# A change to a kernel

A Trainium2 kernel in raw Bass. Each change is traced through the code before it is run; then its result is given, and at the end why.

## The inputs

From the reference program:

~~~python
D_MODEL = 1024
BATCH = 1
SEQ = 512
DEPTH = 1
N_META = 16
CHUNK = 64
N_PAD = CHUNK - N_META
GLA_HEADS = 4
GLA_DK = 128
GLA_DV = 256
GLA_KEY = GLA_HEADS * GLA_DK
GLA_VAL = GLA_HEADS * GLA_DV
GATE_RANK = 16
GATE_TAU = 16.0
SSM_WIDTH = D_MODEL
SSM_GROUP = 16
SSM_GROUPS = SSM_WIDTH // SSM_GROUP
SSM_STATE = 64
D_FF = 4 * D_MODEL
EPS = 1e-6
Q_END = GLA_KEY
K_END = Q_END + GLA_KEY
V_END = K_END + GLA_VAL
R_END = V_END + GLA_VAL
A_END = R_END + GATE_RANK
U_END = A_END + SSM_WIDTH
G1_END = U_END + D_MODEL
IN_WIDTH = G1_END + D_MODEL
N_HEADS = 8
QK_NOPE_DIM = 64
QK_ROPE_DIM = 32
V_HEAD_DIM = 64
Q_LORA_RANK = 384
KV_LORA_RANK = 256
ROPE_BASE = 10000.0
Q_BLOCK = 128
QK_DIM = QK_NOPE_DIM + QK_ROPE_DIM
ATTN_WIDTH = N_HEADS * V_HEAD_DIM
CONV_CHANNELS = 512
CONV_KERNEL = 31
N_GROUPS = 4
EXPERTS_PER_GROUP = 8
TOP_K_IN_GROUP = 2
D_EXPERT = 128
IN_COLS = Q_LORA_RANK + KV_LORA_RANK + QK_ROPE_DIM + 2 * CONV_CHANNELS + 2 * D_MODEL
def setup_inputs(seed=0):
    out = dict(first_inputs(seed))
    for name, value in second_inputs(seed + 1).items():
        if name != "x":
            out[name + "_2"] = value
    return out
def setup_inputs(seed=0):
    import zlib
    import numpy as np
    out = dict(_drawn_inputs(seed))
    spreads = {}
    factors = {'a_re': 8.0,
     'b_re': 3.301,
     'b_im': 3.365,
     'c_re': 3.314,
     'c_im': 3.359,
     'b_glu': 4.515,
     'ada_b_2': 5.447,
     'norm1_g_2': 8.0,
     'norm2_g_2': 8.0,
     'q_norm_g_2': 8.0,
     'w_uq_2': 4.716,
     'kv_norm_g_2': 8.0,
     'conv_b_2': 8.0,
     'conv_ln_g_2': 8.0,
     'conv_ln_b_2': 8.0,
     'router_group_b_2': 8.0,
     'router_expert_b_2': 8.0,
     'final_norm_g_2': 2.754}
    for name, (base, spread) in spreads.items():
        noise = np.random.default_rng([zlib.crc32(name.encode()), seed]).standard_normal(out[name].shape)
        drawn = base * np.exp(spread * noise) if base else spread * noise
        out[name] = __import__('jax').numpy.asarray(drawn.astype(out[name].dtype))
    for name, factor in factors.items():
        out[name] = (out[name] * factor).astype(out[name].dtype)
    return out
~~~

## The kernel

This version passes the check below. Parts that the changes do not touch are left out, as marked.

~~~python
from contextlib import ExitStack
import math
import numpy as np
import concourse.bass as bass
from concourse import mybir
F32 = mybir.dt.float32
I32 = mybir.dt.int32
U32 = mybir.dt.uint32
F32R = mybir.dt.float32r
BF16 = mybir.dt.bfloat16
ALU = mybir.AluOpType
ACT = mybir.ActivationFunctionType
AX = mybir.AxisListType.X
EPS = 1e-6
NT = 528
RING = 3
# ... lines 17 to 36 left out
PLAN = ([("k", i) for i in range(2)] + [("v", i) for i in range(4)] + [("q", i) for i in range(2)]
# ... lines 38 to 68 left out
UNIT = {p: n for n, p in enumerate(PLAN)}
# ... lines 70 to 82 left out
    def sig(self, *names):
        self.n += 1
        for name in names:
            self.table[name] = (self.sem, self.n)
        return self.sem, 1
    def own(self):
        return self.sem, self.n
    def end(self, *name):
        self.table[name] = (self.sem, self.n)
    def wait_ge(self, sem, value):
        if value > self.met.get(sem.name, 0):
            self.g.wait_ge(sem, value)
            self.met[sem.name] = value
class Banks:
    def __init__(self, banks):
        self.banks, self.place = banks, {}
# ... lines 99 to 103 left out
        before = self.tenant.get(i)
# ... lines 105 to 113 left out
    def at(self, *tile):
        return self.banks[self.place[tile]][:, :]
def program(nc, W, wmoe, mcst, vecs, cst, xT, wal, wgu, bc, rw, posr, posc, xslot, yslot, prep, bbar, ushuf, yshuf, kpad, out):
    ctx = ExitStack()
    with ctx:
        MUL, ADD, SUB, MAX = ALU.mult, ALU.add, ALU.subtract, ALU.max
        def semaphore(name):
# ... lines 121 to 128 left out
        weights_stored = [semaphore(f"weights_out_stored{i}") for i in range(2)]
        turn_stored = [semaphore(f"turns_stored{i}") for i in range(2)]
# ... lines 131 to 146 left out
        def at(*name):
            if not counted:
                return values.get(name, (pe_done, 0))
            return values[name]
# ... lines 151 to 154 left out
        banks = Banks([ctx.enter_context(nc.psum_tensor(f"bank{i}", [128, 512], F32)) for i in range(8)])
# ... lines 156 to 160 left out
        small = sbt("small", [128, 64])
        base = (nc.sbuf_base + 31) // 32 * 32
        def tile(name, at_, *dims, dt=F32):
            n = math.prod(dims)
            a = nc.alloc_sbuf_tensor_at(name, [128, n], dt, offset=base + 4 * at_)[:, :]
            if len(dims) == 2:
                a = a.rearrange("p (a b) -> p a b", b=dims[1])
            if len(dims) == 3:
                a = a.rearrange("p (a b c) -> p a b c", b=dims[1], c=dims[2])
            return a
        def vec(name):
            o, n = VOFF[name]
            return vt[:, o:o + n]
# ... lines 174 to 183 left out
        K, LA = tile("k", 0, 4, NT), tile("log_a", 2112, 4, NT)
        PW, rho8, P32 = tile("powers", 13312, 9, 2, 32), tile("chunk_modulus", 13888, 32), tile("ssm_small", 14176, 11, 32)
        alow, e1 = tile("a_low", 14528, NT), tile("exp_gate", 16208, 4, NT)
        Q, VV, VM = tile("q", 18320, 4, 512), tile("v", 20368, 4, 1024), tile("v_meta", 24464, 1024)
        U, O = tile("u", 25488, 8, 8, 66), tile("o", 29712, 8, 512)
        ex, QK = tile("decays", 14528, 3, NT), tile("qk", 16112, 4, 512)
        dc, S, SC = tile("chunk_decay", 4288, 2, 9), tile("gla_state", 33808, 8, 256), tile("gla_scores", 35856, 2, 512)
# ... lines 191 to 193 left out
        BC, EB, EA = tile("bc", 27600, 4, 512), tile("phasors", 33808, 9, 2, 32), tile("phasors8", 34384, 9, 2, 32)
# ... lines 195 to 209 stand in the diff
        tr, Zs = tile("turn_products", 21392, 4, 260), tile("turned_states", 22432, 2, 260)
        YA = [tile(f"y_states{z}", 22952 + 512 * z, 8, 64) for z in range(2)]
# ... lines 212 to 218 stand in the diff
        X, nrm, Z = tile("x", 4096, 8, 512), tile("norm_tmp", 8192, 4, 512), tile("z", 10240, 8, 512)
        rs, x2 = nrm[:, 3, :], tile("x_square", 36872, 512)
        rx, z4 = small[:, 16:20], small[:, 20:24]
        rt4, rt5 = small[:, 44:48], small[:, 48:53]
        hh, hl = tile("h_high", 0, 8, 512, dt=F32R), tile("h_low", 14336, 8, 512, dt=F32R)
        fh, fl, adab = tile("f_high", 18432, 16, 512, dt=F32R), tile("f_low", 26624, 16, 512, dt=F32R), tile("ada_sum", 34816, 2048)
# ... lines 225 to 253 left out
        XH = [tile(f"block_high{z}", 2064 + 1024 * z, 8, 128, dt=F32R) for z in range(2)]
        XL = [tile(f"block_low{z}", 4112 + 1024 * z, 8, 128, dt=F32R) for z in range(2)]
        w3 = [tile(f"parts{z}", 22344 + 4096 * z, 2, 2048, dt=F32R) for z in range(2)]
        YS, PD = tile("block_out", 6160, 2, 512), tile("hidden", 7184, 2, 512)
        TH, TL = tile("hidden_high", 8208, 2, 256, dt=F32R), tile("hidden_low", 8720, 2, 256, dt=F32R)
# ... lines 259 to 268 left out
        ar, ai, ls = vec("a_re"), vec("a_im"), vec("log_step")
        lr, li = PW[:, 1, 0, :], PW[:, 1, 1, :]
# ... lines 271 to 277 stand in the diff
        SET_OF = {c: (n, k) for n, cc in enumerate(SETS) for k, c in enumerate(cc)}
# ... lines 279 to 311 left out
        def tensor(g):
            p = Tally(g, pe_done, values)
            banks.begin()
            def fresh(*tile_):
                b, before = banks.take(*tile_)
                if before:
                    p.wait_ge(*at("free", *before))
                return b
            def mm(o, l, r, first, last_):
                return g.matmul(o, l, r, start=first, stop=last_, skip_group_check=True)
            def three(o, wh, wl, xh, xl, first, last_):
# ... lines 323 to 336 stand in the diff
                        if n == 0 and k == 4:
                            p.wait_ge(*at("low_part", 1))
                        for j, tag, xh, xl, b in grown:
                            m = slice(128 * j, 128 * j + 128)
                            t = three(b, wh[:, k, m], wl[:, k, m], xh[:, k, :], xl[:, k, :], k == 0, k == nk - 1)
                            if k == nk - 1:
                                t.then_inc(*p.sig((name, j, tag), ("used", n)))
# ... lines 344 to 347 left out
                    if beside:
                        beside(nk - 1)
                    return
                for j in range(per):
# ... lines 352 to 363 stand in the diff
            idle = fresh("idle")
            def keep_busy(n):
                for _ in range(n):
                    t = mm(idle[:, 0:128], ones, ident, True, True)
# ... lines 368 to 401 left out
            def kernels(cb):
                p.wait_ge(*at("weights_out", cb))
                p.wait_ge(*at("parameters"))
                b = [fresh("kt", cb, e) for e in range(2)]
                for q in range(4):
                    for k in range(2):
                        for e in range(2):
                            r, o = slice(64 * e, 64 * e + 64), 512 * k + 64 * cb + 16 * q
                            t = mm(b[e][32 * q:32 * q + 32, 0:128], BCf[r, o:o + 32], WO[cb % 2][r, k, 144 * q:144 * q + 128], k == 0, k == 1)
                            if q == 3 and k == 1:
                                t.then_inc(*p.sig(("kt", cb, e)))
                banks.close("kt", cb, 0)
                banks.close("kt", cb, 1)
            for half in range(2):
                for kg in range(2):
                    n = UNIT["v", 2 * half + kg]
                    wh, wl = weights(n, 4, 2048)
# ... lines 419 to 426 left out
                    for m in range(4):
                        lo, hi = 16 + 128 * m, 144 + 128 * m
# ... lines 429 to 459 left out
            for h in range(4):
# ... lines 461 to 480 left out
                for n, cc in enumerate(SETS):
                    p.wait_ge(*at("k_meta", h) if n == 0 else at("k_tokens", h))
                    b = fresh("add", h, n)
                    for k, c in enumerate(cc):
                        o = b[:, 256 * k:256 * k + 256]
                        if c == 0:
                            t = mm(o, ksm, VM[:, hv], True, True)
                        else:
                            r = slice(64 * ((c - 1) % 2), 64 * ((c - 1) % 2) + 64)
# ... lines 490 to 502 stand in the diff
                    b = fresh("o", h, k)
                    for i in range(2):
                        m = 2 * k + i
                        o = slice(256 * i, 256 * i + 256)
                        mm(b[:, o], SC[:, z, 128 * m:128 * m + 128], VV[:, m, hv], i == 0, False)
# ... lines 508 to 539 left out
            def across(cb):
# ... lines 541 to 545 left out
                for q in range(4):
                    for k in range(2):
                        for e in range(2):
                            r = slice(64 * e, 64 * e + 64)
                            t = mm(b[e][:, 64 * q:64 * q + 64], d[k][r, q, 1:9, :], x[r, k, q, :], False, k == 1)
# ... lines 551 to 553 left out
                banks.close("across", cb, 1)
# ... lines 555 to 566 stand in the diff
            one_row("zg", 6)
# ... lines 568 to 621 left out
            def in_halves(name, xh, xl, rows, beside, orders=((0, 1), (0, 1))):
                for z in range(2):
                    for i in orders[z]:
                        n = UNIT[name, i]
                        wh, wl = weights(n, 8, 2048)
# ... lines 627 to 640 left out
            for z in range(2):
                for i in range(2, 4):
                    n = UNIT["wo", i]
                    wh, wl = weights(n, 8, 2048)
# ... lines 645 to 658 left out
            def modulation(q):
                b = fresh("ada", q)
                def column(j):
                    t = mm(b[:, j:j + 1], adab[:, 128 * j:128 * j + 128], ones[:, 0:1], True, True)
                    if j == 15:
                        t.then_inc(*p.sig(("ada", q)))
                        banks.close("ada", q)
# ... lines 666 to 672 left out
            column = None
            in_halves("f1", hh, hl, "h_split", wo_second)
            for hf in range(2):
                for i in range(2 - 2 * hf, 16 - 2 * hf):
# ... lines 677 to 688 left out
                    else:
# ... lines 690 to 706 stand in the diff
                    column = None
                    if PLAN[n + 1][0] == "ada" and PLAN[n + 1][1] % 8 == 7:
                        p.wait_ge(*at("ada_sum", PLAN[n + 1][1]))
                        column = modulation(PLAN[n + 1][1] // 8)
# ... lines 711 to 713 left out
            for z in range(2):
                for kg in range(2):
                    n = UNIT["f2", 14 + kg]
                    wh, wl = weights(n, 8, 2048)
                    p.wait_ge(*at("low", n))
                    if (z, kg) == (1, 0):
                        p.wait_ge(*at("ada_sum", 23))
                        column = modulation(2)
# ... lines 722 to 953 left out
# ... lines 954 to 965 stand in the diff
# ... lines 966 to 972 left out
# ... lines 973 to 989 stand in the diff
# ... lines 990 to 1009 left out
        def scalar(g):
            a = Tally(g, act_done, values)
            def high(n):
# ... lines 1013 to 1080 left out
            def v_out(half):
                for m in (4, 0, 1, 2, 3):
# ... lines 1083 to 1085 left out
                    g.activation(o, b, ACT.Copy).then_inc(*a.sig(("free", "v", half, m), ("v_out", half, m)))
            v_out(0)
            for h in range(4):
# ... lines 1089 to 1094 stand in the diff
                g.activation(e1[:, h, :], e1[:, h, :], ACT.Exp, scale=-1.0).then_inc(*a.sig(("gate_exp", h)))
            for h in range(4):
                a.wait_ge(*at("gate_exp", h))
                g.activation(e1[:, h, :], e1[:, h, :], ACT.Ln, bias=1.0).then_inc(*a.sig(("gate_ln", h)))
            next_high("v", 3)
            def kernel_out(cb):
                if cb:
                    a.wait_ge(kpad_stored, 16 * cb)
                else:
                    a.wait_ge(*at("kernel_zero"))
                for e in range(2):
                    a.wait_ge(*at("kt", cb, e))
                    g.activation(KS[:, e, 112:240], banks.at("kt", cb, e)[:, 0:128], ACT.Copy).then_inc(
                        *a.sig(("free", "kt", cb, e), ("kernel_rows", cb)))
            kernel_out(0)
# ... lines 1110 to 1116 stand in the diff
                    a.wait_ge(*at("ot", h - 2, 1))
                g.activation(QK[:, 2 * z, :], ex0, ACT.Exp, scale=sc).then_inc(*a.sig(("q_decayed", h)))
                g.activation(QK[:, 2 * z + 1, :], ex0, ACT.Exp, scale=-sc).then_inc(*a.sig(("k_decayed", h)))
                g.activation(ex2, cs[:, 16:NT], ACT.Exp, scale=sc).then_inc(*a.sig(("q_carried", h)))
                a.wait_ge(*at("out_decay", h))
                g.activation(ex1, ex1, ACT.Exp, scale=sc).then_inc(*a.sig())
                g.activation(dc[:, z, 1:9], chunks(cs[:, 16:NT])[:, :, 63], ACT.Exp, scale=sc).then_inc(*a.sig(("decayed", h)))
# ... lines 1124 to 1146 left out
            def head_squares(h):
                z = h % 2
                for m in range(4):
                    a.wait_ge(*at("o_raw", h, m // 2))
                    a.wait_ge(*a.own())
                    g.activation(unread, OT[z][:, m, :], ACT.Square,
                                 accum_out=ss[:, 4 * z + m:4 * z + m + 1]).then_inc(*a.sig())
                a.wait_ge(*a.own())
                g.activation(ss[:, 4 * z:4 * z + 4], ss[:, 4 * z:4 * z + 4], ACT.Sqrt, scale=1.0 / 256, bias=eps).then_inc(*a.sig(("root", h)))
            def head_scaled(h):
                z = h % 2
                a.wait_ge(*at("inverse", "root", h))
# ... lines 1159 to 1164 stand in the diff
            next_high("q", 1)
            kernel_out(2)
# ... lines 1167 to 1172 left out
            for h in range(4):
# ... lines 1174 to 1179 left out
                g.activation(kst, banks.at("kst", h).rearrange("p (a m) -> p a m", a=4), ACT.Copy).then_inc(*a.sig(("free", "kst", h), ("k_tokens", h)))
# ... lines 1181 to 1185 left out
                if h == 0:
# ... lines 1187 to 1194 stand in the diff
                    u_row(2, u_stored)
                    u_row(3, u_stored)
                else:
                    row_copy("zg", 2 * h - 2, zgt[2 * h - 2])
# ... lines 1199 to 1207 stand in the diff
            def moduli(cb):
                if cb > 1:
                    a.wait_ge(*at("scanned", cb - 2))
                g.activation(RHO[:, cb % 2, :, 1:65], rho8[:, 4 * cb:4 * cb + 4].unsqueeze(2).to_broadcast([128, 4, 64]), ACT.Copy).then_inc(
# ... lines 1212 to 1235 left out
            a.wait_ge(*at("end", "gla", "pe"))
# ... lines 1237 to 1242 stand in the diff
                    moduli(cb + 1)
# ... lines 1244 to 1673 left out
        def low(t, g, n):
            t.wait_ge(*at("high", n))
            hi = split_in(n, 0).bitcast(F32)
            g.tensor_tensor(split_in(n, 1), ringt[:, n % RING, :], hi, SUB).then_inc(*t.sig(("low", n), ("released", n)))
        def low_part(t, g, n, z):
            w = slice(1024 * z, 1024 * z + 1024)
            t.wait_ge(*at("high_part", n, z))
            hi = wst[:, side(n), 0, w].bitcast(F32)
            g.tensor_tensor(wst[:, side(n), 1, w], ringt[:, n % RING, w], hi, SUB).then_inc(*t.sig(("low_part", z)))
        def vector(g):
            v = Tally(g, dve_done, values)
            def next_low(name, i):
                k = ORDER[UNIT[name, i]] + 1
                if k < len(SPL) and SPL[k] not in POOL_LOW:
                    low(v, g, SPL[k])
# ... lines 1689 to 1694 left out
            g.memset(small[:, 40:41], 1.0).then_inc(*v.sig(("one",)))
# ... lines 1696 to 1699 left out
            v.wait_ge(*at("root", "ms"))
# ... lines 1701 to 1706 stand in the diff
            for k in range(9):
                if k < 8:
                    for w, c in (("scale", slice(0, 512)), ("tail", slice(512, NT))):
                        g.scalar_tensor_tensor(out=HT0[:, k, c], in0=HT0[:, k, c], scalar=vec("g_mix_pre")[:, k:k + 1],
# ... lines 1711 to 1758 left out
            def turns(cb):
                z = cb % 2
                if cb > 1:
                    v.wait_ge(turn_stored[z], 16 * (cb // 2))
                gs = slice(4 * cb, 4 * cb + 4)
                xa = [EA[:, :, k, gs].rearrange("p a q -> p q a").unsqueeze(3).to_broadcast([128, 4, 9, 8]) for k in range(2)]
                xb = [EB[:, 0:8, k, gs].rearrange("p b q -> p q b").unsqueeze(2).to_broadcast([128, 4, 9, 8]) for k in range(2)]
                t = [tE[:, k, :].rearrange("p (q a b) -> p q a b", q=4, a=9) for k in range(4)]
                v.wait_ge(*v.own())
                for n, (i, j) in enumerate(((0, 0), (1, 1), (0, 1), (1, 0))):
                    g.tensor_tensor(t[n], xa[i], xb[j], MUL).then_inc(*v.sig())
                v.wait_ge(*v.own())
                o = [TU[z][:, k, :].rearrange("p (q a b) -> p q a b", q=4, a=9) for k in range(2)]
                g.tensor_tensor(o[0], t[0], t[1], SUB).then_inc(*v.sig())
                g.tensor_tensor(o[1], t[2], t[3], ADD).then_inc(*v.sig(("turns", cb)))
# ... lines 1774 to 1789 left out
            def weights_out(cb):
                z = cb % 2
                gs = slice(4 * cb, 4 * cb + 4)
                pw = [PW[:, :, k, gs].rearrange("p j g -> p g j").unsqueeze(3).to_broadcast([128, 4, 9, 16]) for k in range(2)]
                c_r, c_i = [x[:, gs, :].unsqueeze(2).to_broadcast([128, 4, 9, 16]) for x in (cr, ci)]
                t = [tD[:, k, :].rearrange("p (g j h) -> p g j h", g=4, j=9) for k in range(2)]
                if cb == 0:
                    v.wait_ge(bc_landed, 16)
                if cb > 1:
                    v.wait_ge(weights_stored[z], 16 * (cb // 2))
                    v.wait_ge(*at("kt", cb - 2, 1))
                for k, (x, y, sign) in enumerate(((0, 1, 1.0), (1, 0, -1.0))):
                    v.wait_ge(*v.own())
                    g.tensor_tensor(t[0], pw[x], c_r, MUL).then_inc(*v.sig())
                    g.tensor_tensor(t[1], pw[y], c_i, MUL).then_inc(*v.sig())
                    v.wait_ge(*v.own())
                    g.scalar_tensor_tensor(out=WO[z][:, k, :], in0=tD[:, 0, :], scalar=sign, in1=tD[:, 1, :], op0=MUL, op1=SUB).then_inc(
                        *v.sig(("weights_out", cb)))
# ... lines 1808 to 1873 left out
# ... lines 1874 to 1901 stand in the diff
                v.wait_ge(*at("log_gate", h))
# ... lines 1903 to 1912 left out
            def scale(h):
                z = h % 2
                qi, ki = QK[:, 2 * z, :], QK[:, 2 * z + 1, :]
                v.wait_ge(*at("q_decayed", h))
                v.wait_ge(*at("q_out", 3, 0))
                g.tensor_tensor(qi, Q[:, h, :], qi, MUL).then_inc(*v.sig())
                v.wait_ge(*at("k_decayed", h))
                g.tensor_tensor(ki, K[:, h, 16:NT], ki, MUL).then_inc(*v.sig(("k_in", h)))
                v.wait_ge(*at("q_carried", h))
                g.tensor_tensor(Q[:, h, :], Q[:, h, :], ex2, MUL).then_inc(*v.sig())
                v.wait_ge(*at("decayed", h))
                v.wait_ge(*v.own())
                g.tensor_tensor(K[:, h, :], K[:, h, :], ex1, MUL).then_inc(*v.sig(("k_state", h)))
            def head_inverse(h):
# ... lines 1927 to 1941 stand in the diff
# ... lines 1942 to 1946 left out
                for k, (x, y, op) in enumerate(((0, 1, SUB), (1, 0, ADD))):
# ... lines 1948 to 1950 left out
# ... lines 1951 to 1963 stand in the diff
                v.wait_ge(*at("scores_zero"))
                if h > 1:
                    v.wait_ge(*at("out", h - 2))
                for m in range(4):
# ... lines 1968 to 1978 stand in the diff
                for c in range(8):
# ... lines 1980 to 1987 left out
                    else:
# ... lines 1989 to 2003 stand in the diff
# ... lines 2004 to 2018 left out
                g.tensor_tensor(t[2], s[0], e[:, 1], MUL).then_inc(*v.sig(("free", "sx", cb, 0)))
                v.wait_ge(*at("sx", cb, 1))
                g.tensor_tensor(t[1], s[1], e[:, 1], MUL).then_inc(*v.sig())
                g.tensor_tensor(t[3], s[1], e[:, 0], MUL).then_inc(*v.sig(("free", "sx", cb, 1)))
# ... lines 2023 to 2052 left out
            v.wait_ge(*at("end", "gla", "pe"))
# ... lines 2054 to 2060 stand in the diff
                    weights_in(cb + 2)
# ... lines 2062 to 2111 left out
                    g.tensor_tensor(nrm[:, 2, :], nrm[:, 2, :], nrm[:, j % 2, :], ADD).then_inc(*v.sig((name, "added", j), (name, "square", j)))
# ... lines 2113 to 2257 left out
                            g.tensor_tensor(Z[:, j, :], Z[:, j, :], banks.at("f2", 1, j), ADD).then_inc(*v.sig(("free", "f2", 1, j), ("f2_out", j)))
# ... lines 2259 to 2267 left out
                g.tensor_tensor(Z[:, j, TK[z]], Z[:, j, TK[z]], banks.at("f2", 1, j, z)[:, 0:256], ADD).then_inc(
                    *v.sig(("free", "f2", 1, j, z), ("f2_out", j, z)))
# ... lines 2270 to 2594 left out
                g.tensor_tensor(parts[y][:, 1, :], slots[c % NS], parts[y][:, 0, :].bitcast(F32), SUB).then_inc(*v.sig(("part", c)))
# ... lines 2596 to 2601 left out
                    g.tensor_tensor(XL[z][:, k, :], b, XH[z][:, k, :].bitcast(F32), SUB).then_inc(*v.sig(("free", "xt", n, hf), ("xt_split", n, hf)))
# ... lines 2603 to 2615 left out
                g.tensor_tensor(d[:, 0], d[:, 0], gu[:, :, 1, :], MUL).then_inc(*v.sig(("free", "gu", n, pr)))
# ... lines 2617 to 2680 left out
        def gpsimd(g):
            q = Tally(g, pool_done, values)
            def next_low(name, i):
                k = ORDER[UNIT[name, i]] + 1
                if k < len(SPL) and SPL[k] in POOL_LOW:
                    q.wait_ge(*q.own())
                    low(q, g, SPL[k])
# ... lines 2688 to 2704 left out
            def store_turns(cb):
                q.wait_ge(*at("turns", cb))
                g.dma_start(prep[cb][:, 1152:PREP], TU[cb % 2].rearrange("p k x -> p (k x)")).then_inc(turn_stored[cb % 2], 16)
            def store_weights(cb):
                q.wait_ge(*at("weights_out", cb))
                g.dma_start(prep[cb][:, 0:1152], WO[cb % 2].rearrange("p k x -> p (k x)")).then_inc(weights_stored[cb % 2], 16)
            def store_kernels(cb):
# ... lines 2712 to 2715 left out
                q.wait_ge(*q.own())
# ... lines 2717 to 2743 stand in the diff
                store_kernels(cb)
            q.wait_ge(*at("end", "gla", "pe"))
            q.wait_ge(*at("end", "gla", "act"))
            q.wait_ge(*at("end", "gla", "dve"))
# ... lines 2748 to 2812 left out
        def sync(g):
# ... lines 2814 to 2823 left out
            def loads(lo, hi):
                for n in range(lo, min(hi, NU)):
                    load(n)
# ... lines 2827 to 2843 left out
            here = UNIT["u", 2] + RING + 1
            loads(RING + 1, UNIT["zg", 1] + RING)
# ... lines 2846 to 2852 stand in the diff
# ... lines 2853 to 2857 left out
# ... lines 2858 to 2864 stand in the diff
                    s.wait_ge(*at("across", cb - 2, 1))
                g.dma_start(PK[cb % 2], prep[cb]).then_inc(prep_landed[cb % 2], 16)
            def load_kernels(cb):
                if cb > 1:
                    s.wait_ge(*at("within", cb - 2))
                for s_ in range(8):
                    for e in range(2):
                        x = kpad[cb].rearrange("(q x) w -> x q w", q=4)[0:16, :, 240 * e + 112 - 16 * s_:240 * e + 240 - 16 * s_]
                        g.dma_start(TT[cb % 2][16 * s_:16 * s_ + 16, e::2, :], x).then_inc(tt_landed[cb % 2], 16)
# ... lines 2874 to 2881 stand in the diff
# ... lines 2882 to 2937 left out
def lay(w, n):
    K, N = w.shape
# ... lines 2940 to 2962 left out
    own = p[:, None] % 32 == np.arange(16)[None, :]
# ... lines 2964 to 3017 left out
    three = lambda w: w.reshape(-1, 128, w.shape[1]).transpose(1, 0, 2)
# ... lines 3019 to 3039 left out
~~~

## The check

Each version is built for the chip and then run in the instruction-level simulator with its race detector on. The run must end, and the outputs must be finite and agree with the reference within bounds. A version can fail by a data race, a semaphore race, a deadlock, NaN or inf, wrong values, a read of memory that it has not written, or a refusal by the build. The simulator fills memory that was never written with NaN and refuses most reads of bytes that still belong to an earlier tile. The race detector takes semaphore waits and drains, with what follows from them, as order. Queue order serves between TensorE's matmuls and transposes, except in the row-tile case below; on another engine it does not order a compute instruction's write after an earlier compute instruction's read, whatever the distance. It also counts as data races, when nothing orders them, two engines on one PSUM bank and 32-partition quadrant, reads included; two matmuls from different row tiles of one tiling mode into one bank and quadrant; and two Pool instructions in which different Q7 cores both read or both write the same 16 partitions, the cores being counted from each operand's start partition. A wait on an engine's compute instruction covers its earlier compute instructions. Most reads of SBUF or PSUM bytes last written under another tensor's name are refused, padding included.

## Change 1, to the kernel above

~~~diff
--- before.py
+++ after.py
@@ -195,15 +195,15 @@
         tP = tile("products_early", 29712, 1152)
         tE, tD, tB = [tP[:, 0:n].rearrange("p (k x) -> p k x", k=k) for n, k in ((1152, 4), (1152, 2), (1024, 2))]
         WO = [tile(f"weights_out_early{z}", 30864 + 1152 * z, 2, 576) for z in range(2)]
-        TU = [tile(f"turns_early{z}", 34960 + 576 * z, 2, 288) for z in range(2)]
+        TU = [tile(f"turns_early{z}", o, 2, 288) for z, o in enumerate((34960, 33168))]
         BB, RHO = tile("bbar_in", 0, 2, 512), tile("moduli", 4224, 2, 4, 65)
-        TT = [tile(f"toeplitz{z}", o, 8, 128) for z, o in enumerate((19312, 20336))]
+        TT = [tile(f"toeplitz{z}", o, 8, 128) for z, o in enumerate((24464, 20336))]
         KS, skip, own = tile("kernel_rows", 36880, 2, 240), adat[:, 0:16], adat[:, 16:32]
         KD = tile("skip_diagonal", 37360, 2, 16)
         BCf = BC.rearrange("p k x -> p (k x)")
         GT, SX = tile("g_turned", 14944, 2, 512), tile("states", 17136, 2, 256)
         G, tw = tile("g", 18288, 2, 512), tile("products", 13920, 2, 512)
-        zgt = [tile(f"zg_row{j}", o, 512) for j, o in enumerate((2112, 2640, 3168, 1056, 3696, 1584, 23976, 24488))]
+        zgt = [tile(f"zg_row{j}", o, 512) for j, o in enumerate((2112, 2640, 3168, 1056, 3696, 1584, 19312, 19824))]
         zst = [tile(f"zs_row{j}", (17648, 0)[j], 512) for j in range(2)]
         RP = [[tile(f"r_row{j}_{i}", o, 512) for i, o in enumerate(oo)] for j, oo in enumerate(((13920, 14432), (14944, 33808), (0, 512)))]
         US = [tile(f"u_shuffled{z}", 15968 + 528 * z, 8, 66) for z in range(2)]
@@ -212,7 +212,7 @@
         YG = [tile(f"gelu{z}", 34896 + 512 * z, 8, 64) for z in range(2)]
         PK = [tile(f"weights_out{z}", 33808 + PREP * z, PREP) for z in range(2)]
         SZ = tile("mixed", 15552, 8, 512)
-        sgz = [tile(f"sig_zs{z}", o, 512) for z, o in enumerate((19648, 34384, 36896, 36384))]
+        sgz = [tile(f"sig_zs{z}", o, 512) for z, o in enumerate((24448, 34384, 36896, 36384))]
         oh, ol = tile("o_high", 0, 8, 512, dt=F32R), tile("o_low", 29712, 8, 512, dt=F32R)
         gh, gl = tile("g_high", 20160, 8, 512, dt=F32R), tile("g_low", 24960, 8, NT, dt=F32R)[:, :, 0:512]
         mh, ml, gtmp = tile("m_high", 0, 8, 512, dt=F32R), tile("m_low", 29712, 8, 512, dt=F32R), tile("glu_tmp", 13312, 4, 512)
@@ -271,7 +271,7 @@
         br, bi_, cr, ci = [BC[:, k, :].rearrange("p (g h) -> p g h", h=16) for k in range(4)]
         bg, bgl = vec("b_gate"), vec("b_glu")
         ex0, ex1, ex2 = ex[:, 0, 16:NT], ex[:, 1, :], ex[:, 2, 16:NT]
-        ss = small[:, 32:40]
+        ss, nbg = small[:, 32:40], small[:, 8:12]
         HALVES = ((0, 264), (264, NT))
         TK, TC = (slice(0, 256), slice(256, 512)), (slice(0, 2), slice(2, 4))
         SETS = ((0,), (1, 3), (2, 4), (5, 7), (6,))
@@ -323,14 +323,25 @@
                 mm(o, wh, xh, first, False)
                 mm(o, wh, xl, False, False)
                 return mm(o, wl, xh, False, last_)
+            def in_passes(b, n, wh, wl, m, xh, xl, nk, first, last_, beside=None):
+                p.wait_ge(*at("high", n))
+                for k in range(nk):
+                    mm(b, wh[:, k, m], xh[:, k, :], first and k == 0, False)
+                    mm(b, wh[:, k, m], xl[:, k, :], False, False)
+                    if beside:
+                        beside(k)
+                p.wait_ge(*at("low", n))
+                for k in range(nk):
+                    t = mm(b, wl[:, k, m], xh[:, k, :], False, last_ and k == nk - 1)
+                return t
             def weights(n, nk, size):
                 return [split_in(n, z)[:, 0:size].rearrange("p (k m) -> p k m", k=nk) for z in range(2)]
             def linear(name, i, cuts, nk=8, size=2048, each=None, beside=None, after=None):
                 n = UNIT[name, i]
                 wh, wl = weights(n, nk, size)
                 per = size // nk // 128
-                p.wait_ge(*at("low_part", 0) if n == 0 else at("low", n))
                 if each and i == 0:
+                    p.wait_ge(*at("low_part", 0) if n == 0 else at("low", n))
                     grown = [(j, tag, xh, xl, fresh(name, j, tag)[:, 0:xh.shape[2]]) for j in range(per) for tag, xh, xl in cuts]
                     for k in range(nk):
                         p.wait_ge(*at(each, k))
@@ -352,12 +363,8 @@
                     m = slice(128 * j, 128 * j + 128)
                     for tag, xh, xl in cuts:
                         b = fresh(name, per * i + j, tag)[:, 0:xh.shape[2]]
-                        for k in range(nk):
-                            t = three(b, wh[:, k, m], wl[:, k, m], xh[:, k, :], xl[:, k, :], k == 0, k == nk - 1)
-                            if k == nk - 1:
-                                t.then_inc(*p.sig((name, per * i + j, tag), ("used", n)))
-                            if after:
-                                after(nk * j + k)
+                        t = in_passes(b, n, wh, wl, m, xh, xl, nk, True, True, (lambda k: after(nk * j + k)) if after else None)
+                        t.then_inc(*p.sig((name, per * i + j, tag), ("used", n)))
                         banks.close(name, per * i + j, tag)
             halves = [(n, xnh[:, :, lo:hi], xnl[:, :, lo:hi]) for n, (lo, hi) in enumerate(HALVES)]
             xr = [(0, xnh[:, :, 16:NT], xnl[:, :, 16:NT])]
@@ -490,13 +497,14 @@
                             t = mm(o, kst[r, (c - 1) // 2, :], VV[r, (c - 1) // 2, hv], True, True)
                     t.then_inc(*p.sig(("add", h, n), ("added", h)))
                     banks.close("add", h, n)
-                if h in (0, 2):
-                    kernels(5 + h)
+                if h == 3:
+                    kernels(7)
                 if h == 0:
                     linear("u", 1, halves)
-                    kernels(6)
                 else:
                     linear("zg", h - 1, xr, after=lambda c: turn_o(h - 1) if c == 7 else None)
+                if h < 2:
+                    kernels(5 + h)
                 p.wait_ge(*at("masked", h))
                 p.wait_ge(*at("state", h))
                 for k in range(2):
@@ -555,12 +563,10 @@
             def one_row(name, j):
                 n = UNIT[name, j // 2]
                 wh, wl = weights(n, 8, 2048)
-                p.wait_ge(*at("low", n))
                 m = slice(128 * (j % 2), 128 * (j % 2) + 128)
                 for tag, xh, xl in halves if name == "u" else xr:
                     b = fresh(name, j, tag)[:, 0:xh.shape[2]]
-                    for k in range(8):
-                        t = three(b, wh[:, k, m], wl[:, k, m], xh[:, k, :], xl[:, k, :], k == 0, k == 7)
+                    t = in_passes(b, n, wh, wl, m, xh, xl, 8, True, True)
                     t.then_inc(*p.sig((name, j, tag), ("used", n)))
                     banks.close(name, j, tag)
             turn_weights(0)
@@ -690,17 +696,13 @@
                         c, kg = (i - 8) // 2, (i - 8) % 2
                         n = UNIT["f2", 8 * hf + i - 8]
                         wh, wl = weights(n, 8, 2048)
-                        p.wait_ge(*at("low", n))
                         p.wait_ge(*at("f_split", 16 * hf + 8 * kg + 7))
                         for j in range(2):
                             b = fresh("f2", hf, 2 * c + j) if kg == 0 else banks.at("f2", hf, 2 * c + j)
-                            for k in range(8):
-                                t = three(b, wh[:, k, 128 * j:128 * j + 128], wl[:, k, 128 * j:128 * j + 128],
-                                          fh[:, 8 * kg + k, :], fl[:, 8 * kg + k, :], kg == 0 and k == 0, kg == 1 and k == 7)
-                                if k == 7:
-                                    t.then_inc(*p.sig(("f2", hf, 2 * c + j), ("used", n), ("f_read", hf)))
-                                if column:
-                                    column(8 * j + k)
+                            s = slice(8 * kg, 8 * kg + 8)
+                            t = in_passes(b, n, wh, wl, slice(128 * j, 128 * j + 128), fh[:, s, :], fl[:, s, :], 8, kg == 0, kg == 1,
+                                          (lambda k: column(8 * j + k)) if column else None)
+                            t.then_inc(*p.sig(("f2", hf, 2 * c + j), ("used", n), ("f_read", hf)))
                             if kg:
                                 banks.close("f2", hf, 2 * c + j)
                     n = UNIT["f1", 8 * hf + i] if i < 8 else UNIT["f2", 8 * hf + i - 8]
@@ -954,12 +956,17 @@
             def gate_up(n, pr, kh):
                 z, c = n % 2, PLACE[n, "ex", 2 * pr + kh]
                 u = parts[c % NP].rearrange("p a (k m) -> p a k m", k=4)
-                p.wait_ge(*at("part", c))
-                p.wait_ge(*at("xt_split", n, 1))
+                p.wait_ge(*at("part_high", c))
+                p.wait_ge(*at("xt_high", n, 1))
                 b = fresh("gu", n, pr) if kh == 0 else banks.at("gu", n, pr)
                 for k in range(4):
-                    t = three(b, XH[z][:, 4 * kh + k, :], XL[z][:, 4 * kh + k, :], u[:, 0, k, :], u[:, 1, k, :],
-                              kh == 0 and k == 0, kh == 1 and k == 3)
+                    mm(b, XH[z][:, 4 * kh + k, :], u[:, 0, k, :], kh == 0 and k == 0, False)
+                p.wait_ge(*at("xt_split", n, 1))
+                for k in range(4):
+                    mm(b, XL[z][:, 4 * kh + k, :], u[:, 0, k, :], False, False)
+                p.wait_ge(*at("part", c))
+                for k in range(4):
+                    t = mm(b, XH[z][:, 4 * kh + k, :], u[:, 1, k, :], False, kh == 1 and k == 3)
                 t.then_inc(*p.sig(("gu", n, pr), ("part_used", c), ("xt_read", n)))
                 if kh:
                     banks.close("gu", n, pr)
@@ -973,17 +980,20 @@
             def down(n, pr):
                 z, c = pr % 2, PLACE[n, "dn", pr]
                 u = parts[c % NP].rearrange("p a (e m) -> p a e m", e=2)
+                p.wait_ge(*at("part_high", c))
+                p.wait_ge(*at("th_high", n, pr))
+                b = [(fresh if pr == 0 else banks.at)("y", n, hf) for hf in range(2)]
+                for hf in range(2):
+                    for e in range(2):
+                        mm(b[hf], TH[:, z, 128 * e:128 * e + 128], u[:, 0, e, 512 * hf:512 * hf + 512], pr == 0 and e == 0, False)
                 p.wait_ge(*at("part", c))
+                for hf in range(2):
+                    for e in range(2):
+                        mm(b[hf], TH[:, z, 128 * e:128 * e + 128], u[:, 1, e, 512 * hf:512 * hf + 512], False, False)
                 p.wait_ge(*at("th_split", n, pr))
-                if pr == 0:
-                    for hf in range(2):
-                        fresh("y", n, hf)
                 for hf in range(2):
-                    b = banks.at("y", n, hf)
-                    cols = slice(512 * hf, 512 * hf + 512)
                     for e in range(2):
-                        t = three(b, TH[:, z, 128 * e:128 * e + 128], TL[:, z, 128 * e:128 * e + 128], u[:, 0, e, cols], u[:, 1, e, cols],
-                                  pr == 0 and e == 0, pr == 3 and e == 1)
+                        t = mm(b[hf], TL[:, z, 128 * e:128 * e + 128], u[:, 0, e, 512 * hf:512 * hf + 512], False, pr == 3 and e == 1)
                     t.then_inc(*p.sig(("y", n, hf), ("part_used", c), ("th_read", n, pr)))
                     if pr == 3:
                         banks.close("y", n, hf)
@@ -1089,6 +1099,9 @@
                 for z, (lo, hi) in enumerate(HALVES):
                     a.wait_ge(*at("gate", h, z))
                     g.activation(e1[:, h, lo:hi], banks.at("gate", h, z)[:, 0:hi - lo], ACT.Abs, bias=bg[:, h:h + 1]).then_inc(*a.sig(("gate_abs", h, z)))
+                    a.wait_ge(*at("gate_bias"))
+                    g.activation(LA[:, h, lo:hi], banks.at("gate", h, z)[:, 0:hi - lo], ACT.Relu, bias=nbg[:, h:h + 1], scale=-1.0).then_inc(
+                        *a.sig(("free", "gate", h, z), ("gate_relu", h)))
             next_high("v", 2)
             for h in range(4):
                 a.wait_ge(*at("gate_abs", h, 1))
@@ -1110,7 +1123,7 @@
             v_out(1)
             def decays(h):
                 z = h % 2
-                sc = 1.0 / 16.0
+                sc = -1.0 / 16.0
                 cs = LA[:, h, :]
                 a.wait_ge(*at("in_decay", h))
                 if h > 1:
@@ -1159,6 +1172,16 @@
                 for m in range(4):
                     g.activation(OT[z][:, m, :], OT[z][:, m, :], ACT.Copy,
                                  scale=ss[:, 4 * z + m:4 * z + m + 1]).then_inc(*a.sig(("o_scaled", h)))
+            def o_out(h):
+                if h == 0:
+                    a.wait_ge(*at("weights_out", 6))
+                if h in (1, 2):
+                    a.wait_ge(weights_stored[h - 1], 64)
+                for dv in range(2):
+                    j = 2 * h + dv
+                    a.wait_ge(*at("ot", h, dv))
+                    g.activation(O[:, j, :], banks.at("ot", h, dv), ACT.Copy, scale=vec("gla_norm_g")[:, j:j + 1]).then_inc(
+                        *a.sig(("free", "ot", h, dv), ("head", h, dv)))
             next_high("q", 0)
             kernel_out(1)
             copies("q", 0, 2, 1, lambda j, c: Q[:, j, :], 128.0 ** -0.5)
@@ -1187,8 +1210,8 @@
                     next_high("u", 1)
                 else:
                     next_high("zg", h - 1)
-                if h in (0, 2):
-                    kernel_out(5 + h)
+                if h == 3:
+                    kernel_out(7)
                 if h in (1, 2):
                     g.activation(small[:, 42:43], eps, ACT.Exp).then_inc(*a.sig())
                 if h == 0:
@@ -1199,9 +1222,10 @@
                 if h < 3:
                     decays(h + 1)
                 if h:
+                    o_out(h - 1)
                     row_copy("zg", 2 * h - 1, zgt[2 * h - 1])
-                if h == 0:
-                    kernel_out(6)
+                if h < 2:
+                    kernel_out(5 + h)
             next_high("zg", 3)
             head_squares(3)
             a.end("end", "gla", "act")
@@ -1237,6 +1261,7 @@
             a.wait_ge(*at("end", "gla", "dve"))
             head_scaled(3)
             row_copy("zg", 6, zgt[6])
+            o_out(3)
             moduli(0)
             for cb in range(8):
                 if cb < 7:
@@ -1701,6 +1726,7 @@
             g.reciprocal(rt5, rt5).then_inc(*v.sig(("inverse", "ms")))
             low_part(v, g, 0, 0)
             v.wait_ge(vecs_landed, 16)
+            g.tensor_scalar(nbg, bg, -1.0, None, MUL).then_inc(*v.sig(("gate_bias",)))
             for k in range(4):
                 v.wait_ge(x_landed[k], 16)
             v.wait_ge(*at("ms", "scale"))
@@ -1874,28 +1900,22 @@
             unit(EA[:, 1])
             phasors(EA)
             next_low("v", 0)
-            for cb in range(4):
-                turns(cb)
+            turns(0)
+            turns(1)
             next_low("v", 1)
             weights_out(0)
-            for h in range(4):
-                for z, (lo, hi) in enumerate(HALVES):
-                    v.wait_ge(*at("gate_abs", h, z))
-                    g.tensor_scalar(LA[:, h, lo:hi], banks.at("gate", h, z)[:, 0:hi - lo], bg[:, h:h + 1], 0.0, ADD, ALU.min).then_inc(
-                        *v.sig(("free", "gate", h, z)))
+            turns(2)
             next_low("v", 2)
             v.wait_ge(*v.own())
             parameters()
             weights_out(1)
             for h in range(4):
                 v.wait_ge(*at("gate_ln", h))
-                g.tensor_tensor(LA[:, h, :], LA[:, h, :], e1[:, h, :], SUB).then_inc(*v.sig(("log_gate", h)))
+                v.wait_ge(*at("gate_relu", h))
+                g.tensor_tensor(LA[:, h, :], LA[:, h, :], e1[:, h, :], ADD).then_inc(*v.sig(("log_gate", h)))
             next_low("v", 3)
             weights_out(2)
-            turns(4)
-            turns(5)
-            next_low("q", 0)
-            weights_out(3)
+            turns(3)
             def decays(h):
                 z = h % 2
                 cs = LA[:, h, :]
@@ -1927,15 +1947,6 @@
                 z = h % 2
                 v.wait_ge(*at("root", h))
                 g.reciprocal(ss[:, 4 * z:4 * z + 4], ss[:, 4 * z:4 * z + 4]).then_inc(*v.sig(("inverse", "root", h)))
-            def o_out(h):
-                if h in (1, 2):
-                    v.wait_ge(weights_stored[h - 1], 64)
-                for dv in range(2):
-                    j = 2 * h + dv
-                    v.wait_ge(*at("ot", h, dv))
-                    v.wait_ge(*v.own())
-                    g.tensor_scalar(O[:, j, :], banks.at("ot", h, dv), vec("gla_norm_g")[:, j:j + 1], None, MUL).then_inc(
-                        *v.sig(("free", "ot", h, dv), ("head", h, dv)))
             def weights_in(cb):
                 if cb:
                     v.wait_ge(*at("gt", cb - 1, 1))
@@ -1951,13 +1962,16 @@
                     v.wait_ge(*v.own())
                     g.tensor_tensor(G[:, k, :], tw[:, 0, :], tw[:, 1, :], op).then_inc(*v.sig(("g", cb, k)))
             decays(0)
-            turns(6)
+            next_low("q", 0)
+            weights_out(3)
+            turns(4)
             next_low("q", 1)
             weights_out(4)
+            turns(5)
+            scale(0)
+            turns(6)
             turns(7)
-            scale(0)
             next_low("u", 0)
-            weights_out(5)
             for h in range(4):
                 z = h % 2
                 v.wait_ge(*at("scores", h))
@@ -1968,11 +1982,6 @@
                     c = slice(128 * m, 128 * m + 128)
                     g.copy_predicated(SC[:, z, c], con("tril").bitcast(I32), banks.at("scores", h)[:, c]).then_inc(
                         *v.sig(("free", "scores", h), ("masked", h)))
-                if h == 0:
-                    next_low("u", 1)
-                else:
-                    head_inverse(h - 1)
-                    next_low("zg", h - 1)
                 if h == 0:
                     for x in range(2):
                         v.wait_ge(turn_stored[x], 64)
@@ -1989,15 +1998,16 @@
                         v.wait_ge(*v.own())
                         g.scalar_tensor_tensor(out=S[:, c, :], in0=S[:, c - 1, :], scalar=dc[:, z, c:c + 1], in1=b, op0=MUL, op1=ADD).then_inc(
                             *v.sig(*names))
-                if h == 0:
-                    weights_out(6)
+                if h:
+                    head_inverse(h - 1)
+                if h < 2:
+                    weights_out(5 + h)
                 if h < 3:
                     decays(h + 1)
-                if h:
-                    o_out(h - 1)
+                next_low(*(("zg", h - 1) if h else ("u", 1)))
                 if h < 3:
                     scale(h + 1)
-                if h == 1:
+                if h == 2:
                     last_weights()
                 if h == 3:
                     v.wait_ge(bbar_landed, 16)
@@ -2054,7 +2064,6 @@
             v.wait_ge(*at("end", "gla", "act"))
             head_inverse(3)
             weights_in(1)
-            o_out(3)
             for cb in range(8):
                 scan(cb)
                 if cb < 6:
@@ -2717,27 +2726,27 @@
                 g.tensor_tensor(KS[:, :, 112:128], KS[:, :, 112:128], KD, ADD).then_inc(*q.sig())
                 q.wait_ge(*q.own())
                 g.dma_start(kpad[cb], KS.rearrange("p e w -> p (e w)")).then_inc(kpad_stored, 16)
-            for cb in range(4):
-                store_turns(cb)
+            g.memset(SC, 0.0).then_inc(*q.sig(("scores_zero",)))
+            store_turns(0)
+            store_turns(1)
             store_weights(0)
+            store_turns(2)
             q.wait_ge(*at("parameters"))
             g.dma_start(bbar, BC[:, 0:2, :].rearrange("p k x -> p (k x)")).then_inc(bbar_stored, 16)
             q.wait_ge(diag_landed, 32)
+            store_weights(1)
             store_kernels(0)
-            store_weights(1)
             store_weights(2)
-            store_turns(4)
-            store_turns(5)
+            store_turns(3)
             store_kernels(1)
             store_weights(3)
+            store_turns(4)
             store_kernels(2)
+            store_weights(4)
+            store_turns(5)
             store_turns(6)
-            store_weights(4)
             store_kernels(3)
             store_turns(7)
-            for z in range(2):
-                q.wait_ge(turn_stored[z], 64)
-            g.memset(SC, 0.0).then_inc(*q.sig(("scores_zero",)))
             store_kernels(4)
             for cb in range(5, 8):
                 store_weights(cb)
@@ -2846,7 +2855,7 @@
             s.wait_ge(bbar_stored, 16)
             s.wait_ge(*at("kst", 1))
             g.dma_start(BB.rearrange("p k x -> p (k x)"), bbar).then_inc(bbar_landed, 16)
-            loads(UNIT["zg", 1] + RING, here)
+            loads(UNIT["zg", 1] + RING, here - 1)
             def shuffled(cb):
                 if cb > 1:
                     s.wait_ge(*at("within", cb - 2))
@@ -2858,7 +2867,6 @@
             s.wait_ge(*at("ot", 2, 1))
             shuffled(0)
             shuffled(1)
-            s.wait_ge(*at("end", "gla", "pe"))
             def load_prepared(cb):
                 if cb > 1:
                     s.wait_ge(*at("across", cb - 2, 0))
@@ -2874,8 +2882,11 @@
             def back_by_channel(cb):
                 s.wait_ge(ya_stored[cb % 2], 16 * (cb // 2 + 1))
                 g.dma_start(U[:, cb, :, 2:66], yshuf[cb].rearrange("s p c -> p s c")).then_inc(yb_landed[cb % 2], 16)
+            s.wait_ge(*at("added", 3))
             s.wait_ge(kpad_stored, 128)
             load_kernels(0)
+            loads(here - 1, here)
+            s.wait_ge(*at("end", "gla", "pe"))
             load_prepared(0)
             load_prepared(1)
             load_kernels(1)
~~~

### Trace

1. Hunks in diff order.
 - Tiles: `TU[1]` to 33168, `TT[0]` to 24464, `zgt[6]` and `zgt[7]` to 19312 and 19824, `sgz[0]` to 24448; `nbg` is `small[:, 8:12]`.
 - TensorE: `in_passes` puts all high-weight products before the wait for the low part, in `linear`, `one_row` and `f2`; `kernels(5..7)` move; `gate_up` and `down` are split by readiness.
 - ScalarE: Relu writes `LA`, `sc` changes sign, `o_out` arrives from VectorE, `kernel_out(6)` and `(7)` move.
 - VectorE: `nbg` is written, turns and weights are reordered, `head_inverse`, `next_low` and `last_weights` move.
 - Pool: SC memset goes first, stores are reordered. Sync: `load_kernels(0)` moves ahead of the end of GLA, and one ring load is delayed.

2. `TU[1]` spans 33168..33744. `WO[1]` is 32016..33168 and EB starts at 33808, so both neighbours are clear. Later O rows 6 and 7 span 32784..33808. `o_out(3)` runs after ScalarE waits for `("end","gla","dve")`, and VectorE waited `turn_stored[x], 64` at h=0. The stores of `TU[1]` are therefore finished.

3. `TU[0]` ends at 35536 and SC starts at 35856, so the early memset no longer meets turns. EA ends at 34960. Is some older tile still live at 35856..36880? No printed early tile lies there; the declarations left out are not guessed at. VectorE still waits for `scores_zero` before `copy_predicated`.

4. `TT[0]` is 24464..25488, exactly VM. VM is read by the c==0 matmul of each `add`. Sync now waits for `("added", 3)`, whose table value is the last set of head 3, after the last VM read. U starts at 25488 and `YA[1]` ends at 23976. The overlap with `gl` row 0 (from 24960) replaces the old overlap of `TT[0]` with `gh` row 0 (from 20160). `gl` is the remainder of `gh`, so it comes no earlier than the row that already had to follow the old TT reads.

5. `zgt[6]` is 19312..19824 and `zgt[7]` 19824..20336. Both lie in Q (18320..20368), and the printed copy of row 6 follows the waits for the end of GLA. G ends at 19312 and `TT[1]` starts at 20336. Later, `zgt[6]` meets SZ row 7 (19136..19648) and `zgt[7]` meets `gh` row 0. The old `zgt[7]` at 24488..25000 already met `gl` row 0. The consumer of row 6 is left out; in row order it precedes the write of SZ row 7. `sgz[0]` at 24448..24960 sits between `gh` (ends 24256) and `gl` (24960); its overlap with `TT[0]` existed before, at 19648.

6. Gate arithmetic. Relu of -(x+b) plus ln(1+exp(-|x+b|)) is the negative of the former log gate. Every printed use is an Exp with `sc`, now -1/16, so signs agree. `nbg` is written after `vecs_landed`, and ScalarE waits for `gate_bias`. VectorE waits for both `gate_ln` and `gate_relu`. The bank is read only by ScalarE, and `free` rides on the second read.

7. `in_passes`. Are the low activation parts ready before `("low", n)`? `xnl` was complete for the first unit through `each`, and `f_split` is waited for explicitly. Only the very first product has start; the last low product has stop. For f2, kg=0 has first and kg=1 has last. The column and `turn_o` callbacks write other banks, so interleaving is harmless. At c=7, `turn_o` runs between products of an open group, which the flags permit.

8. Can that `turn_o` hang? It needs the scaled head h-1, which needs `head_inverse(h-1)`, now after VectorE's state loop for h. That loop needs `add` h, which TensorE issued before `linear("zg", h-1)`. No cycle. `next_low("zg", h-1)` at the end of h serves the next head's unit.

9. Turn stores. `turns(2)` needs store 0, `turns(3)` store 1, `turns(4)` store 2, `turns(5)` store 3, all early in Pool order. `turns(6)` needs store 4, behind `store_kernels(1)`. `turns(7)` needs store 5, behind `store_kernels(2)` and `store_weights(4)`; `weights_out(4)` is earlier on VectorE. `scale(0)` now precedes `turns(6)`, and `store_kernels(3)` follows `store_turns(6)`. A cycle would close if ScalarE's `decays(0)` sat behind `kernel_out(4)`; that call is left out.

10. Late kernels. `weights_out(5)` is on VectorE at h=0 and (6) at h=1, and TensorE runs the matching kernels after its linear. `kernel_out(5)` and (6) close those iterations. `last_weights` at h=2 precedes kernels(7) at h=3. `kernel_out(7)` needs 112 on `kpad_stored`, from `store_kernels(6)`, reached after `kernel_out(6)`. The 128 for sync then follows. The delayed ring load stands behind these on sync, ahead of sync's own wait for the end of GLA.

11. `o_out` on ScalarE. Rows 0 and 1 (29712..30736) lie in `tP`; the wait for `weights_out` 6 covers all earlier VectorE work there. Rows 2 and 3 touch `WO[0]`: `weights_stored[0]` at 64 covers the DMA, and `kernel_out(6)`, issued earlier on ScalarE, waited for TensorE's reads. Rows 4 and 5 (31760..32784) touch `WO[1]`: `weights_stored[1]` at 64 plus `kernel_out(7)` first in h=3 cover store and reads. `last_weights` already followed `o_out(0)` in the passing code, so it does not scratch over rows 0 and 1. Its body is left out, so scratch in rows 2 and 3 cannot be excluded.

12. Does a VectorE reader of O lose program order? The Trainium skill's Vector engine page says even same-engine read-after-write needs a wait. `("head", h, dv)` keeps its name and resolves to ScalarE's count. The consumers are left out.

13. MoE. `gate_up` waits `part_high` and `xt_high`, then `xt_split` before XL, then `part` before the low weights. `down` does likewise with `th_high` and `th_split`, but waits `part` before `th_split`. Each y bank starts at pr=0, e=0 and stops at its last TL product. The signals named `*_high` lie in omitted producers; the printed low splits read those high parts, so a signal there is needed already. The final inc follows all reads, so `part_used`, `xt_read` and `th_read` stay true.

14. Nothing printed fails. The riskiest new access is ScalarE's write of O over `WO[1]` for head 2, closed by `kernel_out(7)`'s wait on `("kt", 7, e)` and by `a.wait_ge(weights_stored[h - 1], 64)`. What remains is in unseen lines: `nbg`'s columns, `last_weights`' scratch and the first tenants of SC. The forecast is a pass.

Verdict before the run: it passes the check (chance of passing: 71 in 100).

### Result

The version passed the check. It also gave the right result on a Trainium2 chip.

## Why change 1 passed

A near version read memory that it had not written, or went out of bounds:

~~~text
RuntimeError: Attempt to read data for sbuf tensor zg_row6_102 (id: 65) accessed memory that's potentially conflicting with
  - sig_zs0_123 (line 165, 
~~~

From that version to this one:

~~~diff
--- before.py
+++ after.py
@@ -213,5 +213,5 @@
         PK = [tile(f"weights_out{z}", 33808 + PREP * z, PREP) for z in range(2)]
         SZ = tile("mixed", 15552, 8, 512)
-        sgz = [tile(f"sig_zs{z}", o, 512) for z, o in enumerate((19648, 34384, 36896, 36384))]
+        sgz = [tile(f"sig_zs{z}", o, 512) for z, o in enumerate((24448, 34384, 36896, 36384))]
         oh, ol = tile("o_high", 0, 8, 512, dt=F32R), tile("o_low", 29712, 8, 512, dt=F32R)
         gh, gl = tile("g_high", 20160, 8, 512, dt=F32R), tile("g_low", 24960, 8, NT, dt=F32R)[:, :, 0:512]
~~~

The riskiest placement is `zgt[6]`. The change moves `zg_row6` from 23976 to 19312, so it covers 19312..19824 in 4-byte words. With `sgz[0]` still at 19648, `sig_zs0` would cover 19648..20160 and share 176 words, 19648..19824, with that row. The near version had this layout, and its message names the same pair: a read of `zg_row6` met memory conflicting with `sig_zs0`. Likely `sig_zs0` had been written while the row was still to be read; the consumers are left out.

The line that keeps this right is `sgz = [tile(f"sig_zs{z}", o, 512) for z, o in enumerate((24448, 34384, 36896, 36384))]`. It puts `sig_zs0` at 24448..24960, after `g_high` ends at 24256 and exactly where `g_low` begins. That range meets neither `zgt[6]` nor `zgt[7]` (19824..20336).

In the kernel before the change, `sgz[0]` at 19648 was harmless to row 6, because the row lay at 23976..24488. The new range does overlap the moved `toeplitz0` (24464..25488), as the old pair overlapped at 19648..20160. The rule is the check's: most reads of bytes last written under another tensor's name are refused.

The trace in hindsight. The forecast was right. Step 5 decided it, but only partly: it gave the right new interval for `sgz[0]` and the right range for `zgt[6]`, yet never tested row 6 against the old 19648, the collision that made the move necessary. Step 5's "in row order it precedes the write of SZ row 7" rests on left-out consumers, and so do step 3's tenants of SC, step 11's scratch of `last_weights`, step 8's chain through `turn_o`, step 12's readers of O and step 13's `*_high` producers. The pass settles these doubts for the simulator; the chip run shows only a right result.

To carry over. When a change moves a hand-placed tile, intersect its new range with every tile whose life may overlap, including those placed by other lines, and check that a companion move leaves no shared words before the last read.
